# A change to a kernel

A Trainium2 kernel in Tile for eight cores. Each change is traced through the code before it is run; then its result is given, and at the end why.

## The inputs

From the reference program:

~~~python
D_MODEL = 1024
BATCH = 1
SEQ = 1024
DEPTH = 1
CTX_LEN = 256
GRID_W = 64
D_MIX = D_MODEL
D_LRU = D_MIX // 2
LRU_BLOCKS = 8
LRU_BLOCK_W = D_LRU // LRU_BLOCKS
CONV_W = 4
LRU_C = 8.0
GLA_HEADS = 4
D_GLA_V = D_MIX - D_LRU
D_GLA_K = D_GLA_V // 2
GLA_DK = D_GLA_K // GLA_HEADS
GLA_DV = D_GLA_V // GLA_HEADS
GATE_RANK = 16
GATE_TAU = 16.0
GLA_CHUNK = 64
N_EXPERTS = 32
TOP_K = 4
D_EXPERT = D_MODEL
SWIGLU_LIMIT = 7.0
SWIGLU_ALPHA = 1.702
MOE_BLOCK = 128
N_MOD = 6
DEEPNORM_ALPHA = (2.0 * DEPTH) ** 0.25
DEEPNORM_BETA = (8.0 * DEPTH) ** -0.25
LN_EPS = 1e-5
RMS_EPS = 1e-6
SPLIT_SIZES = (D_LRU, D_LRU, D_GLA_K, D_GLA_K, D_GLA_V, D_GLA_V, GATE_RANK)
D_IN = sum(SPLIT_SIZES)
SPLIT_POINTS = tuple(sum(SPLIT_SIZES[:i + 1]) for i in range(len(SPLIT_SIZES) - 1))
kernel_name = "hymba_rglru_gla_moe_dit_layer"
f32 = jnp.float32
~~~

The reference program's inputs, by name, type and shape, before any split over the cores:

~~~text
x: bfloat16 [1, 1024, 1024]
c: bfloat16 [1, 1024]
ctx: bfloat16 [1, 256, 1024]
c_ctx: bfloat16 [1024]
w_ada: bfloat16 [1, 1024, 6144]
b_ada: bfloat16 [1, 6144]
w_in: bfloat16 [1, 1024, 2576]
conv_w: bfloat16 [1, 4, 512]
conv_b: bfloat16 [1, 512]
lru_wa: bfloat16 [1, 2, 8, 64, 64]
lru_ba: bfloat16 [1, 2, 512]
lru_wx: bfloat16 [1, 2, 8, 64, 64]
lru_bx: bfloat16 [1, 2, 512]
lru_lam: bfloat16 [1, 2, 512]
gla_wa: bfloat16 [1, 2, 16, 256]
gla_ba: bfloat16 [1, 2, 256]
gla_norm_g: bfloat16 [1, 512]
w_out: bfloat16 [1, 1024, 1024]
ln1_g: bfloat16 [1, 1024]
ln1_b: bfloat16 [1, 1024]
w_router: bfloat16 [1, 1024, 32]
b_router: bfloat16 [1, 32]
w_gate: bfloat16 [1, 32, 1024, 1024]
b_gate: bfloat16 [1, 32, 1024]
w_up: bfloat16 [1, 32, 1024, 1024]
b_up: bfloat16 [1, 32, 1024]
w_down: bfloat16 [1, 32, 1024, 1024]
b_down: bfloat16 [1, 32, 1024]
ln2_g: bfloat16 [1, 1024]
ln2_b: bfloat16 [1, 1024]
~~~

## The kernel

This version passes the check below. Parts that the changes do not touch are left out, as marked.

~~~python
from contextlib import ExitStack
import concourse.bass as bass
from concourse import mybir
from concourse.masks import make_identity
from concourse.libnrt import PhysicalAddress
from concourse.replica_groups import get_dma_mask_from_physical, logical_to_physical_core_id
BF = mybir.dt.bfloat16
F32 = mybir.dt.float32
F16 = mybir.dt.float16
I32 = mybir.dt.int32
U32 = mybir.dt.uint32
A = mybir.AluOpType
AF = mybir.ActivationFunctionType
AX = mybir.AxisListType
ALPHA = 2.0 ** 0.25
GROUPS = [list(range(8))]
ALL = ("core_a", "core_b", "hbm")
def input_shard_spec():
    return {
        "w_ada": (None, None, ALL),
        "b_ada": (None, ALL),
        "conv_w": (None, None, ALL),
# ... lines 23 to 36 left out
def kernel(tc, ins, outs):
    nc = tc.nc
    V, S, G, T, SY = nc.vector, nc.scalar, nc.gpsimd, nc.tensor, nc.sync
    ET = mybir.EngineType
    es = ExitStack()
    arena = es.enter_context(tc.sbuf_pool(name="arena", bufs=1))
    per = es.enter_context(tc.sbuf_pool(name="per", bufs=1))
    dram = es.enter_context(tc.tile_pool(name="dram", bufs=1, space=bass.MemoryType.DRAM))
    names = {}
    def at(off, shape, dt, name):
        names[name] = names.get(name, 0) + 1
        return arena.tile(shape, dt, name="%s_%d" % (name, names[name]), offset=off)
    SLOT = [65536 + 16384 * i for i in range(7)]
# ... lines 50 to 55 left out
    crow = per.tile([16, 128], BF, name="crow")
    S.dma_start(out=crow[0:8, :], in_=ins["c"][0, :].rearrange("(k p) -> k p", p=128))
    S.dma_start(out=crow[8:16, :], in_=ins["c_ctx"][:].rearrange("(k p) -> k p", p=128))
    sm = per.tile([128, 6], BF, name="sm")
    S.dma_start(out=sm[:, 3:4], in_=ins["lru_lam"][0].rearrange("d (c o) -> (d c) o", o=1))
    wada = at(SLOT[0], [128, 8, 768], BF, "wada")
    wav = ins["w_ada"][0].rearrange("(k p) n -> p k n", p=128)
    for q in range(4):
        SY.dma_start(out=wada[:, 2 * q:2 * q + 2, :], in_=wav[:, 2 * q:2 * q + 2, :])
    bada = at(41728, [2, 768], BF, "bada")
    S.dma_start(out=bada[:], in_=ins["b_ada"][0:1, :].broadcast_to([2, 768]))
# ... lines 67 to 73 left out
        SY.dma_start(out=wq[:, :, o:o + 64], in_=w_in[:, bass.ds(off, 64)].rearrange("(k p) n -> p k n", p=128))
    SY.dma_start(out=wq[:, :, 256:272], in_=w_in[:, 2560:2576].rearrange("(k p) n -> p k n", p=128))
    xraw = [at(SLOT[3] + 4096 * j, [128, 2, 1024], BF, "xraw") for j in range(5)]
    def loadx(eng, j):
        src = ins["x"][0, 256 * j:256 * j + 256, :] if j < 4 else ins["ctx"][0]
        eng.dma_start(out=xraw[j][:], in_=src.rearrange("(j p) n -> p j n", p=128))
    convw = per.tile([64, 4], BF, name="convw")
    SY.dma_start(out=convw[:], in_=ins["conv_w"][0].rearrange("t c -> c t"), allow_slow_non_contiguous=True)
    gw = per.tile([33, 2, 64], BF, name="gw")
    V.memset(gw[:], 0.0)
    wrx = per.tile([128, 2, 128], BF, name="wrx")
    V.memset(wrx[:], 0.0)
    SY.dma_start(out=gw[0:16], in_=ins["gla_wa"][0].rearrange("d r k -> r d k"))
    SY.dma_start(out=gw[32:33], in_=ins["gla_ba"][0:1])
    for d in range(2):
        SY.dma_start(out=sm[64 * d:64 * d + 64, 0:1], in_=ins["conv_b"][0:1, :].rearrange("o c -> c o"))
    SY.dma_start(out=sm[:, 1:2], in_=ins["lru_ba"][0].rearrange("d (c o) -> (d c) o", o=1))
    SY.dma_start(out=sm[:, 2:3], in_=ins["lru_bx"][0].rearrange("d (c o) -> (d c) o", o=1))
# ... lines 92 to 94 left out
    xown = per.tile([128, 1024], BF, name="xown")
    SY.dma_start(out=xown[:], in_=ins["x"][0, bass.ds(pid * 128, 128), :])
    gnb = per.tile([128, 512], BF, name="gnb")
    SY.dma_start(out=gnb[:], in_=ins["gla_norm_g"][0:1, :].broadcast_to([128, 512]))
    bgr = per.tile([64, 128], BF, name="bgr")
    SY.dma_start(out=bgr[0:32, :], in_=ins["b_gate"][0].rearrange("e (k p) -> (e k) p", p=128))
    SY.dma_start(out=bgr[32:64, :], in_=ins["b_up"][0].rearrange("e (k p) -> (e k) p", p=128))
    wrt = per.tile([128, 8, 32], BF, name="wrt")
    SY.dma_start(out=wrt[:], in_=ins["w_router"][0].rearrange("(k p) n -> p k n", p=128))
    bro = per.tile([1, 32], BF, name="bro")
    SY.dma_start(out=bro[:], in_=ins["b_router"][0:1, :])
    idb = per.tile([128, 128], BF, name="idb")
    make_identity(nc, idb[:])
    epsc = per.tile([128, 6], F32, name="epsc")
    for i, v in enumerate((1e-5, 1e-6, -2.0794415416798357, 1.0)):
        V.memset(epsc[:, i:i + 1], v)
    part_i = per.tile([128, 1], I32, name="part_i")
# ... lines 112 to 114 left out
    idf = per.tile([128, 128], F32, name="idf")
    V.tensor_copy(idf[:], idb[:])
    onesb = per.tile([128, 128], BF, name="onesb")
    V.memset(onesb[:], 1.0)
    cps = pt.tile([128, 16], BF, name="cps", tag="tr")
    T.transpose(cps[:], crow[:], idb[0:16, 0:16])
    cst = per.tile([128, 3, 16], F32, name="cst")
    V.tensor_copy(cst[:, 0, :], cps[:])
    S.activation(cst[:, 1, :], cst[:, 0, :], AF.Tanh, scale=0.5)
    V.tensor_scalar(cst[:, 2, :], cst[:, 1, :], 1.0, 0.5, A.add, A.mult)
    sil = per.tile([128, 2, 8], BF, name="sil")
    V.tensor_tensor(sil[:].rearrange("p v k -> p (v k)"), cst[:, 0, :], cst[:, 2, :], A.mult)
    aps = [pp.tile([128, 512], F32, name="ap%d" % i, tag="pp") for i in range(2)]
# ... lines 128 to 132 left out
    rv = per.tile([128, 8, 4, 4], BF, name="rv")
    G.memset(rv[:], 1.0)
    smk = per.tile([128, 20, 64], BF, name="smk")
    G.memset(smk[:], 1.0)
    G.memset(smk[:, :, 0:1], 0.0)
    part_f = per.tile([128, 1], F32, name="part_f")
    V.tensor_copy(part_f[:], part_i[:])
    iota_h = per.tile([128, 1152], F16, name="iota_h")
    V.tensor_copy(iota_h[:], iota_i[:])
    trash = per.tile([128, 2, 3], F32, name="trash")
# ... lines 143 to 145 left out
    tri = per.tile([128, 128], BF, name="tri")
    V.tensor_scalar(tri[:], iota_i[:, 0:128], part_f[:], None, A.is_ge)
    jrev = per.tile([128, 128], BF, name="jrev")
    prev_ = per.tile([128, 1], F32, name="prev_")
    V.tensor_scalar(prev_[:], part_f[:], -1.0, 127.0, A.mult, A.add)
    V.tensor_scalar(jrev[:], iota_i[:, 0:128], prev_[:], None, A.is_equal)
    m0 = per.tile([128, 128], BF, name="m0")
    V.tensor_copy(m0[:], tri[:])
    V.memset(m0[0:64, 64:128], 0)
    ahi = per.tile([128, 2, 128], BF, name="ahi")
# ... lines 156 to 159 left out
    sel = per.tile([16, 8, 128], BF, name="sel")
# ... lines 161 to 174 left out
    V.tensor_tensor(modrow[:, 384:768], aps[1][0:2, 0:384], bada[:, 384:768], A.add)
    modall = at(SLOT[6] + 5120, [16, 768], F32, "modall")
    with tc.collective(replica_groups=GROUPS, shared_outs=[modall[:]], sems=1) as cc:
        (rs,) = cc.sems
        inc = cc.remote_dma_broadcast_einops(modall[:], modrow[:], remote_sem=rs, repeat="R p n -> S (R p) n")
        cc.wait_inc(rs, inc, acquire=[modall[:]], expected_ns=5000)
    for j in range(5):
        loadx(G, j)
    sp = per.tile([128, 4], F32, name="sp")
    S.preload_act_table_set("natural_log_exp_and_others")
    smf = per.tile([128, 6], F32, name="smf")
    V.tensor_copy(smf[:, 3:4], sm[:, 3:4])
    S.activation(sp[:, 0:1], smf[:, 3:4], AF.Abs)
    S.activation(sp[:, 1:2], sp[:, 0:1], AF.Exp, scale=-1.0)
    S.activation(sp[:, 3:4], sp[:, 1:2], AF.Ln, bias=epsc[:, 3:4])
    V.tensor_scalar(sp[:, 2:3], smf[:, 3:4], -1.0, 0.0, A.mult, A.max)
    kh = per.tile([128, 2], F32, name="kh")
    V.tensor_tensor(kh[:, 0:1], sp[:, 2:3], sp[:, 3:4], A.add)
    V.tensor_scalar(kh[:, 0:1], kh[:, 0:1], 4.0, None, A.mult)
    V.tensor_scalar(kh[:, 1:2], kh[:, 0:1], -1.0, None, A.mult)
    xT = at(0, [128, 8, 1280], BF, "xT")
    def xtrans(j):
        c0 = 256 + 256 * j if j < 4 else 0
        for h in range(2):
            tp = pt.tile([128, 8, 128], BF, name="tp", tag="tr")
            for k in range(8):
                T.transpose(tp[:, k, :], xraw[j][:, h, 128 * k:128 * k + 128], idb[:])
            dst = xT[:, :, c0 + 128 * h:c0 + 128 * h + 128]
            if h and j != 3:
                S.copy(dst, tp[:])
            else:
                V.tensor_copy(dst, tp[:])
    Sb = at(60032, [128, 2, 64, 19], BF, "Sb")
    G.memset(Sb[:], 0.0)
    mcp = pz.tile([128, 6, 16], F32, name="mcp", tag="pz")
    for j in range(6):
        T.transpose(mcp[:, j, :], modall[:, j * 128:j * 128 + 128], idf[0:16, 0:16])
    modb = per.tile([16, 768], BF, name="modb")
    G.tensor_copy(modb[:], modall[:])
    mcol = per.tile([128, 16, 2], F32, name="mcol")
    mc4 = mcol[:, 0:12, :].rearrange("p (r j) v -> p j r v", j=6)
    V.tensor_copy(mc4, mcp[:, :, 0:4].rearrange("p j (r v) -> p j r v", v=2))
    V.tensor_copy(mcol[:, 12:16, :], mcp[:, 0:4, 4:6])
    g2c = per.tile([128, 8], F32, name="g2c")
    V.tensor_copy(g2c[:, 0:2], mcp[:, 4:6, 12])
    V.tensor_copy(g2c[:, 2:8], mcp[:, :, 14])
    scf = per.tile([128, 8, 2], F32, name="scf")
    V.tensor_scalar(scf[:], mcol[:, 8:16, :], 1.0, None, A.add)
    shb = per.tile([128, 8, 2], BF, name="shb")
    xtrans(0)
    wsx = at(24832, [128, 8, 272], BF, "wsx")
    wsc = at(29184, [128, 8, 272], BF, "wsc")
    for k in range(8):
        V.tensor_scalar(wsx[:, k, :], wq[:, k, :], scf[:, k, 0:1], None, A.mult)
        if k == 1:
            V.tensor_copy(shb[:], mcol[:, 0:8, :])
    xtrans(1)
    cdg = at(54144, [64, 4, 2, 64], BF, "cdg")
    for tap in range(4):
        for d in range(2):
            V.tensor_scalar(cdg[:, tap, d, :], idb[0:64, 0:64], convw[:, tap:tap + 1], None, A.mult)
    pb = per.tile([128, 3, 2], F32, name="pb")
    def pbias(b, o, m):
        bp = pt.tile([128, 2], F32, name="bp", tag="tr")
        for k in range(8):
            T.matmul(bp[0:m, :], wq[:, k, o:o + m], shb[:, k, :], start=(k == 0), stop=(k == 7))
        V.tensor_copy(pb[0:m, b, :], bp[0:m, :])
    sink = dram.tile([2, 8], F32, name="sink")
    SY.dma_start(out=sink[0:1], in_=modall[0:1, 0:8])
    wg = at(SLOT[1], [128, 8, 1024], BF, "wg")
    for q in range(2):
        SY.dma_start(out=wg[:, 4 * q:4 * q + 4, 0:512], in_=w_in[512 * q:512 * q + 512, 512:1024].rearrange("(k p) n -> p k n", p=128))
        SY.dma_start(out=wg[:, 4 * q:4 * q + 4, 512:1024], in_=w_in[512 * q:512 * q + 512, 2048:2560].rearrange("(k p) n -> p k n", p=128))
    wo = at(SLOT[2], [128, 8, 1024], BF, "wo")
    for q in range(2):
        for h in range(2):
            SY.dma_start(out=wo[64 * h:64 * h + 64, 4 * q:4 * q + 4, :], in_=ins["w_out"][0, 512 * h + 256 * q:512 * h + 256 * q + 256, :].rearrange("(r p) n -> p r n", p=64))
    def load(i, chunks=8, slot=None):
        n = ("w_gate", "w_up", "w_down")[i % 3]
        w_ = at(SLOT[(3, 4, 5, 6, 0, 1, 2, 3, 4, 5, 6, 0)[i] if slot is None else slot], [128, 8, 1024], BF, "we")
        src = ins[n][0, i // 3].rearrange("(k p) n -> p k n", p=128)
        c = 8 // chunks
        for q in range(chunks):
            SY.dma_start(out=w_[:, c * q:c * q + c, :], in_=src[:, c * q:c * q + c, :])
        return w_
    WE = [load(i) for i in range(3)]
    yacc = [dram.tile([1408, 512], BF, name="yacc%d" % hf) for hf in range(2)]
    zero = per.tile([128, 512], BF, name="zero")
    G.memset(zero[:], 0.0)
    for hf in range(2):
        SY.dma_start(out=yacc[hf][0:1024, :].rearrange("(p a) n -> p a n", p=128), in_=zero[:].unsqueeze(1).broadcast_to([128, 8, 512]))
    def drow(n, off):
        t = at(off, [128, 1024], BF, n + "_b")
        SY.dma_start(out=t[:], in_=ins[n][0:1, :].broadcast_to([128, 1024]))
        return t
    chunks = ((256, 512, 0, wsx), (768, 512, 0, wsx), (0, 256, 1, wsc))
    lo, hi = slice(0, 64), slice(64, 128)
    def perm(t, c):
        return t.rearrange("p (w r) -> p r w", r=16)[:, 8 * c:8 * c + 8, :]
    def permr(t, c):
        rr = slice(15, 7, -1) if c == 0 else slice(7, None, -1)
        return t.rearrange("p (w r) -> p r w", r=16)[:, rr, ::-1]
    def nat(t):
        return t.rearrange("p (r w) -> p r w", w=64)
    def addb(eng, out, in_, b):
        if eng is V:
            V.tensor_scalar(out, in_, b, None, A.add)
        else:
            S.activation(out, in_, AF.Identity, bias=b)
    def proj(b, o, m, ci):
        c0, n, vec, w = chunks[ci]
        pj = pp.tile([128, 512], F32, name="pj", tag="pp")
        for k in range(8):
            T.matmul(pj[0:m, 0:n], w[:, k, o:o + m], xT[:, k, c0:c0 + n], start=(k == 0), stop=(k == 7))
        return pj
    def ev_alow(pj, ci):
        bias = pb[0:16, 2, chunks[ci][2]:chunks[ci][2] + 1]
        if ci < 2:
            addb(V, alow[0:16, 256 + 512 * ci:768 + 512 * ci], pj[0:16, 0:512], bias)
        else:
            addb(V, alow[0:16, 0:256], pj[0:16, 0:256], bias)
    def ev_xl(pj, ci):
        bias = pb[lo, 0, chunks[ci][2]:chunks[ci][2] + 1]
        if ci < 2:
            addb(V, xlp[:, 8 * ci:8 * ci + 8, 2:66], nat(pj[lo, 0:512]), bias)
        else:
            addb(V, xlc[:, 2:258], pj[lo, 0:256], bias)
    def ev_v(pj, ci, eng=S):
        bias = pb[hi, 0, chunks[ci][2]:chunks[ci][2] + 1]
        if ci < 2:
            addb(eng, perm(vch[:, 256:1280], ci), nat(pj[hi, 0:512]), bias)
        else:
            addb(eng, vch[:, 0:256], pj[hi, 0:256], bias)
    def ev_qk(pj, ci, t, rows, eng, half):
        bias = pb[rows, 1, chunks[ci][2]:chunks[ci][2] + 1]
        dst = slice(64 * half, 64 * half + 64)
        x = t[dst, t.shape[1] - 1024:]
        if ci < 2:
            addb(eng, (permr if half else perm)(x, ci), nat(pj[rows, 0:512]), bias)
        else:
            c = t[dst, 0:256]
            addb(eng, c[:, ::-1] if half else c, pj[rows, 0:256], bias)
    u = at(33536, [128, 1280], BF, "u")
    ti_ = at(36096, [128, 1280], BF, "ti")
    hs = at(38656, [128, 1280], BF, "hs")
    az = at(SLOT[0], [128, 1280], F32, "az")
    lag = at(SLOT[0] + 5120, [128, 1280], F32, "lag")
    bc = at(SLOT[0] + 10240, [128, 1280], F32, "bc")
    tr_ = at(SLOT[6], [128, 1280], F32, "tr")
    la_ = at(SLOT[6] + 5120, [128, 1280], F32, "la")
    a2 = at(SLOT[6] + 10240, [128, 1280], F32, "a2")
    zps = [None] * 3
    def zgate(i):
        z = pt.tile([128, 512], F32, name="z", tag="tr") if i == 0 else pz.tile([128, 512], F32, name="z", tag="pz")
        n = 256 if i == 0 else 512
        for d in range(2):
            if i == 0:
                rhs = alow[:, 0:256] if d == 0 else alow[:, 0:256][:, ::-1]
            else:
                v3 = alow[:, 256:1280].rearrange("p (r w) -> p w r", w=64)
                if d == 0:
                    rhs = v3[:, 32 * (i - 1):32 * i, :]
                else:
                    ws = slice(63, 31, -1) if i == 1 else slice(31, None, -1)
                    rhs = v3[:, ws, ::-1]
            out = z[64 * d:64 * d + 64, 0:n]
# ... lines 341 to 344 left out
    PC = ((0, 256), (256, 512), (768, 512))
    def z_abs(i):
        c0, n = PC[i]
        S.activation(az[:, c0:c0 + n], zps[i][:, 0:n], AF.Abs)
    def z_exp(i):
        c0, n = PC[i]
        S.activation(az[:, c0:c0 + n], az[:, c0:c0 + n], AF.Exp, scale=-1.0)
    def z_ln(i):
        c0, n = PC[i]
        S.activation(az[:, c0:c0 + n], az[:, c0:c0 + n], AF.Ln, bias=epsc[:, 3:4])
    def z_la(i):
        c0, n = PC[i]
        V.scalar_tensor_tensor(lag[:, c0:c0 + n], zps[i][:, 0:n], 0.0, az[:, c0:c0 + n], A.min, A.subtract)
    def z_scan(i):
        c0, n = PC[i]
        V.tensor_tensor_scan(bc[:, c0:c0 + n], smk[:].rearrange("p c j -> p (c j)")[:, c0:c0 + n], lag[:, c0:c0 + n], 0.0, A.mult, A.add)
    def conv(ci):
        c0, n, vec, w = chunks[ci]
        cv = pp.tile([128, 512], F32, name="cv", tag="pp")
        for tap in range(4):
            rhs = xlc[:, tap:tap + 256] if ci == 2 else xlp[:, 8 * ci:8 * ci + 8, tap:tap + 64]
            out = cv[:, 0:n] if ci == 2 else nat(cv[:, 0:n])
            T.matmul(out, cdg[:, tap].rearrange("p d c -> p (d c)"), rhs, start=(tap == 0), stop=(tap == 3))
        return cv
    def ev_u(cv, ci):
        c0, n, vec, w = chunks[ci]
        V.tensor_scalar(u[0:64, c0:c0 + n], cv[0:64, 0:n], smf[0:64, 0:1], None, A.add)
    def ev_ur(cv, ci, eng):
        c0, n, vec, w = chunks[ci]
        rv0 = (768, 256, 0)[ci]
        addb(eng, u[64:128, rv0:rv0 + n][:, ::-1], cv[64:128, 0:n], smf[64:128, 0:1])
    def gates(p):
        c0, n = PC[p]
        for i, dst in ((0, tr_), (1, ti_)):
            gp = pz.tile([128, 512], F32, name="gp", tag="pz")
            T.matmul(gp[:, 0:n], wrx[:, i, :], u[:, c0:c0 + n], start=True, stop=True)
            S.activation(dst[:, c0:c0 + n], gp[:, 0:n], AF.Tanh, scale=0.5, bias=hb[:, i:i + 1])
    xtrans(2)
    V.tensor_copy(smf[:, 0:3], sm[:, 0:3])
    hb = per.tile([128, 2], F32, name="hb")
    V.tensor_scalar(hb[:], smf[:, 1:3], 0.5, None, A.mult)
    for k in range(8):
        if k < 5:
            G.tensor_scalar(wsc[:, k, :], wq[:, k, :], scf[:, k, 1:2], None, A.mult)
        else:
            S.activation(wsc[:, k, :], wq[:, k, :], AF.Copy, scale=scf[:, k, 1:2])
    pbias(2, 256, 16)
    pa0 = proj(2, 256, 16, 0)
# ... lines 393 to 399 left out
    tp = pt.tile([128, 8, 128], BF, name="tp", tag="tr")
# ... lines 401 to 450 left out
    dct = per.tile([128, 20], F32, name="dct")
    dcz = per.tile([128, 20], F32, name="dcz")
# ... lines 453 to 456 left out
    pq2 = proj(1, 128, 128, 2)
    S.activation(dct[:], b3[:, :, 63], AF.Exp, scale=1.0 / 16)
    S.activation(eb2[:], bc[:], AF.Exp, scale=-1.0 / 16)
    uoT = per.tile([128, 8, 128], BF, name="uoT")
    for k in range(8):
# ... lines 462 to 465 left out
    vp = pt.tile([128, 10, 64], BF, name="vp", tag="tr")
# ... lines 467 to 479 left out
    ev_qk(pq1, 1, q2, lo, S, 1)
    dce = at(SLOT[0], [128, 64, 19], F32, "dce")
    G.tensor_copy(dce[:], dcz[:, 0:19].unsqueeze(1).broadcast_to([128, 64, 19]))
    G.tensor_scalar(ti_[:], ti_[:], 1.0, None, A.add)
    G.tensor_tensor(ti_[:], ti_[:], u[:], A.mult)
    kps = []
    for lo_, n in ((0, 8), (8, 2)):
        kp = pt.tile([128, 8, 128], BF, name="kp", tag="tr")
# ... lines 488 to 490 left out
    vr = pp.tile([128, 8, 64], F32, name="vr", tag="pp")
    T.matmul(vr[:], jrev[:], vT[:, 2:10, 0:64][:, ::-1, :], start=True, stop=True)
    vc = pp.tile([128, 2, 64], F32, name="vc", tag="pp")
    T.matmul(vc[:], jrev[:], vT[:, 0:2, 0:64][:, ::-1, :], start=True, stop=True)
    V.tensor_copy(vT[:, 2:10, 64:128], vr[:])
    V.tensor_copy(vT[:, 0:2, 64:128], vc[:])
    S.activation(eb[:], bc[:, 256:1280], AF.Exp, scale=1.0 / 16, bias=epsc[:, 2:3])
    V.tensor_tensor(qd[:], q2[:], eb[:], A.mult)
    S.activation(la_[:], tr_[:], AF.Exp, scale=kh[:, 1:2], bias=kh[:, 1:2])
    S.activation(tr_[:], tr_[:], AF.Tanh, scale=kh[:, 0:1], bias=kh[:, 0:1])
    S.activation(a2[:], la_[:], AF.Square)
    kvd = at(5120, [128, 64, 19], F32, "kvd")
    kvn = kvd[:].rearrange("p v n -> p n v")
    for g0 in (0, 8, 16):
        gn_ = min(8, 19 - g0)
        kva = pp.tile([128, 4, 64], F32, name="kva", tag="pp")
        kvb = pp.tile([128, 4, 64], F32, name="kvb", tag="pp")
# ... lines 508 to 518 left out
    for hf, d in ((0, 0), (1, 1), (0, 1), (1, 0)):
        if True:
            sc_ = pp.tile([128, 4, 128], F32, name="sc_", tag="pp")
# ... lines 522 to 531 left out
    for hf in range(2):
        gg = pz.tile([128, 512], F32, name="gg", tag="pz")
        for k in range(8):
            T.matmul(gg[:], uoT[:, k, :], wg[:, k, 512 * hf:512 * hf + 512], start=(k == 0), stop=(k == 7))
        ggs.append(gg)
    S.preload_act_table_set("sqrt_and_others")
    S.copy(gs[:], ggs[0][:])
    Sx = at(31104, [128, 64, 19], BF, "Sx")
    V.tensor_tensor_scan(Sx[:].rearrange("p v n -> p (v n)"), dce[:].rearrange("p v n -> p (v n)"), kvd[:].rearrange("p v n -> p (v n)"), 0.0, A.mult, A.add)
    for d in range(2):
        h_ = slice(64 * d, 64 * d + 64)
        V.tensor_copy(Sb[h_, d], Sx[h_])
    S.activation(a2[:], a2[:], AF.Sqrt, scale=0.0625)
    S.preload_act_table_set("exp_and_others")
    S.activation(garg[:, 1, :], ggs[1][:], AF.Tanh, scale=0.5)
    V.tensor_tensor(tr_[:], ti_[:], a2[:], A.mult)
    V.tensor_tensor_scan(hs[:], la_[:], tr_[:], 0.0, A.mult, A.add)
    ysend = at(31232, [128, 1024], BF, "ysend")
    for hf in range(2):
        op = pp.tile([128, 512], F32, name="op", tag="pp")
# ... lines 552 to 567 left out
    for hf in range(2):
        hp = pp.tile([128, 512], F32, name="hp", tag="pp")
        T.matmul(hp[0:64, :], idb[:, 0:64], hs[:, 256 + 512 * hf:768 + 512 * hf], start=True, stop=False)
        T.matmul(hp[0:64, :], idb[:, 64:128], hrev[:, 512 * hf:512 * hf + 512], start=False, stop=True)
        if hf:
            V.tensor_copy(ysend[0:64, 512:1024], hp[0:64, :])
        else:
            S.copy(ysend[0:64, 0:512], hp[0:64, :])
    S.activation(garg[:, 0, :], garg[:, 0, :], AF.Tanh, scale=0.5)
    V.scalar_tensor_tensor(gmix[:, :, 1, :], garg[:, 1, :].rearrange("p (r c) -> p r c", r=8), 1.0, ggs[1][:].rearrange("p (r c) -> p r c", r=8), A.add, A.mult)
    V.scalar_tensor_tensor(gmix[:, :, 1, :], gmix[:, :, 1, :], 0.5, gnb[:].rearrange("p (r c) -> p r c", r=8), A.mult, A.mult)
    V.scalar_tensor_tensor(gmix[:, :, 0, :], garg[:, 0, :].rearrange("p (r c) -> p r c", r=8), 1.0, gs[:].rearrange("p (r c) -> p r c", r=8), A.add, A.mult)
    for i in range(12):
        wrm = pz.tile([128, 512], F32, name="wrm", tag="pz")
        T.matmul(wrm[:], idb[:], wo[:, i % 8, 0:512], start=True, stop=True)
    gtp = pt.tile([128, 8, 128], BF, name="gtp", tag="tr")
# ... lines 584 to 593 left out
    sink3 = dram.tile([1, 8], BF, name="sink3")
    SY.dma_start(out=sink3[:], in_=yrecv[0:1, 0, 0:8])
    l1g = drow("ln1_g", 47872)
    l1b = drow("ln1_b", 49920)
    bdn = per.tile([32, 1024], BF, name="bdn")
    SY.dma_start(out=bdn[:], in_=ins["b_down"][0])
    WE += [load(3), load(4)]
    gt = at(52224, [128, 4, 384], BF, "gt")
    up = at(55296, [128, 4, 384], BF, "up")
    dT = at(58368, [128, 8, 384], BF, "dT")
    obs = []
    for i in range(6):
        t = at(36864 + 1024 * i, [128, 512], BF, "ob")
        G.memset(t[:], 0.0)
        obs.append(t)
    for t in (gt, up, dT):
        G.memset(t[:], 0.0)
    def bcast(off, nm, to=None, add=0.0, eng=None):
        t = per.tile([128, 1024], BF, name=nm) if to is None else at(to, [128, 1024], BF, nm)
        for hf in range(2):
            p_ = pp.tile([128, 512], F32, name="p_", tag="pp")
            a0 = off + 512 * hf
            while a0 < off + 512 * hf + 512:
                R = a0 // 768
                a1 = min(off + 512 * hf + 512, 768 * (R + 1))
                T.matmul(p_[:, a0 - off - 512 * hf:a1 - off - 512 * hf], sel[:, R, :], modb[:, a0 - 768 * R:a1 - 768 * R], start=True, stop=True)
                a0 = a1
            if hf and eng is None:
                V.tensor_scalar(t[:, 512 * hf:512 * hf + 512], p_[:], add, None, A.add)
            else:
                S.activation(t[:, 512 * hf:512 * hf + 512], p_[:], AF.Copy, bias=add)
        return t
    osq = at(0, [128, 8, 128], BF, "osq")
    V.tensor_tensor(osq[64:128], yrecv[64:128], yrecv[64:128], A.mult)
    ssp = pz.tile([128, 4, 128], F32, name="ssp", tag="pz")
# ... lines 629 to 634 left out
    rsf = at(8192, [128, 4, 128], F32, "rsf")
    S.activation(rsf[64:128], ssp[64:128], AF.Ln, scale=1.0 / 128, bias=epsc[64:128, 1:2])
    S.activation(rst[64:128], rsf[64:128], AF.Exp, scale=-0.5)
    yt4 = yT[:].rearrange("p (h w) t -> p h w t", w=2)
    V.tensor_tensor(yT[0:64], yrecv[0:64], gate[0:64], A.mult)
# ... lines 640 to 643 left out
    btmp = at(30720, [128, 1024], BF, "btmp")
    V.tensor_tensor(btmp[:], l1b[:], A1b[:], A.mult)
    V.tensor_tensor(B1b[:], B1b[:], btmp[:], A.add)
    V.tensor_tensor(A1b[:], A1b[:], l1g[:], A.mult)
    zp = per.tile([128, 1024], F32, name="zp")
    stt_ = per.tile([128, 2, 6], F32, name="l1st")
    for hf in range(2):
        yp = pp.tile([128, 512], F32, name="yp", tag="pp")
        for R in range(8):
            T.matmul(yp[:], yT[:, R, :], wo[:, R, 512 * hf:512 * hf + 512], start=(R == 0), stop=(R == 7))
        s_ = slice(512 * hf, 512 * hf + 512)
        V.tensor_tensor(zp[:, s_], yp[:], g1b[:, s_], A.mult)
        V.scalar_tensor_tensor(zp[:, s_], xown[:, s_], ALPHA, zp[:, s_], A.mult, A.add)
        V.bn_stats(stt_[:, hf, :], zp[:, s_])
    def rstd(st, nm, between):
        mv = per.tile([128, 4], F32, name=nm + "mv")
        V.bn_aggr(mv[:, 0:2], st[:])
        S.activation(mv[:, 2:3], mv[:, 1:2], AF.Ln, bias=epsc[:, 0:1])
        S.activation(mv[:, 2:3], mv[:, 2:3], AF.Exp, scale=-0.5)
        between(mv[:, 0:1])
        V.scalar_tensor_tensor(mv[:, 3:4], mv[:, 0:1], -1.0, mv[:, 2:3], A.mult, A.mult)
        return mv
    hx = at(6144, [128, 1024], BF, "hx")
    zn = at(8192, [128, 1024], BF, "zn")
    mv = rstd(stt_, "l1", lambda mu: V.scalar_tensor_tensor(zn[:, 0:512], zp[:, 0:512], mu, A1b[:, 0:512], A.subtract, A.mult))
    S.activation(zn[:, 512:1024], zp[:, 512:1024], AF.Identity, scale=mv[:, 2:3], bias=mv[:, 3:4])
    V.scalar_tensor_tensor(hx[:, 0:512], zn[:, 0:512], mv[:, 2:3], B1b[:, 0:512], A.mult, A.add)
    V.tensor_tensor(zn[:, 512:1024], zn[:, 512:1024], A1b[:, 512:1024], A.mult)
    V.tensor_tensor(hx[:, 512:1024], zn[:, 512:1024], B1b[:, 512:1024], A.add)
    hbuf = dram.tile([1024, 1024], BF, name="hbuf")
    w4 = at(28672, [4, 8, 128], F32, "w4")
    offs = per.tile([128, 3, 4], F32, name="offs")
    for sb in range(3):
        G.memset(offs[:, sb, :], -384.0 * sb)
    with tc.collective(replica_groups=GROUPS, shared_outs=[hbuf[:], w4[:]], sems=2) as cc:
        rh, rw = cc.sems
        inch = 0
        for c0, c1 in ((0, 512), (512, 768)):
            inch += cc.remote_dma_broadcast_einops(hbuf[:, c0:c1], hx[:, c0:c1], remote_sem=rh, repeat="R p n -> S (R p) n")
        hT = at(10240, [128, 8, 128], BF, "hT")
        tp = pt.tile([128, 8, 128], BF, name="tp", tag="tr")
# ... lines 685 to 688 left out
        lgp = pp.tile([128, 32], F32, name="lgp", tag="pp")
# ... lines 690 to 692 left out
        lg = per.tile([128, 32], F32, name="lg")
        V.tensor_copy(lg[:], lgp[:])
        m8 = per.tile([128, 8], F32, name="m8")
        V.max(m8[:], lg[:])
        nmx = per.tile([128, 2], F32, name="nmx")
        V.tensor_scalar(nmx[:, 0:1], m8[:, 0:1], -1.0, None, A.mult)
        ew = per.tile([128, 32], F32, name="ew")
        S.activation(ew[:], lg[:], AF.Exp, bias=nmx[:, 0:1])
        V.scalar_tensor_tensor(ew[:], lg[:], m8[:, 3:4], ew[:], A.is_ge, A.mult)
        V.reduce_sum(nmx[:, 1:2], ew[:], axis=AX.X)
        V.reciprocal(nmx[:, 1:2], nmx[:, 1:2])
        V.tensor_scalar(ew[:], ew[:], nmx[:, 1:2], None, A.mult)
        wTp = pt.tile([128, 128], F32, name="wTp", tag="tr")
        T.transpose(wTp[0:32, :], ew[:], idf[:])
        wT = per.tile([32, 128], F32, name="wT")
        V.tensor_copy(wT[:], wTp[0:32, :])
        incw = cc.remote_dma_broadcast_einops(w4[:], wT[:], remote_sem=rw, rearrange="R (S e) t -> S e R t")
        inch += cc.remote_dma_broadcast_einops(hbuf[:, 768:1024], hx[:, 768:1024], remote_sem=rh, repeat="R p n -> S (R p) n")
        cc.wait_inc(rw, incw, acquire=[w4[:]], expected_ns=5000)
        cc.wait_inc(rh, inch, acquire=[hbuf[:]], expected_ns=10000)
    bgp = pt.tile([128, 64], BF, name="bgp", tag="tr")
    T.transpose(bgp[:], bgr[:], idb[0:64, 0:64])
    bgc = per.tile([128, 64], F32, name="bgc")
    V.tensor_copy(bgc[:, 0:32], bgp[:, 0:32])
    V.tensor_scalar(bgc[:, 32:64], bgp[:, 32:64], 1.0, None, A.add)
    wTb = per.tile([32, 128], BF, name="wTb")
    V.tensor_copy(wTb[:], wT[:])
    g2b = bcast(5120, "g2b")
    wkp = pt.tile([128, 8, 4], F32, name="wkp", tag="tr")
    for R in range(8):
        T.transpose(wkp[:, R, :], w4[:, R, :], idf[0:4, 0:4])
    msk = per.tile([128, 8, 4], BF, name="msk")
    V.tensor_scalar(msk[:], wkp[:], 0.0, None, A.is_gt)
    pos = pp.tile([128, 8, 4], F32, name="pos", tag="pp")
# ... lines 727 to 729 left out
    cntp = pp.tile([128, 4], F32, name="cntp", tag="pp")
# ... lines 731 to 733 left out
    slot = per.tile([128, 8, 4], F32, name="slot")
    V.tensor_tensor(slot[:], pos[:], msk[:], A.mult)
    V.tensor_scalar(slot[:], slot[:], -1.0, None, A.add)
    fx = per.tile([128, 4, 3], F32, name="fx")
    gi = per.tile([128, 4, 3, 2], U32, name="gi")
    ft = per.tile([128, 2, 3], F32, name="ft")
    cnt = per.tile([128, 4], F32, name="cnt")
    cf = per.tile([128, 3, 4], F32, name="cf")
    cnti = per.tile([128, 5, 4], I32, name="cnti")
    cmx = per.tile([128, 2], F32, name="cmx")
# ... lines 744 to 749 left out
    ge = per.tile([128, 4, 32], BF, name="ge")
    slf = slot[:].rearrange("p r e -> p (r e)")
    for b in range(4):
        V.tensor_scalar(ge[:, b, :], slf, 128.0 * b, None, A.is_ge)
    bm = per.tile([128, 3, 32], BF, name="bm")
    V.tensor_tensor(bm[:], ge[:, 0:3, :], ge[:, 1:4, :], A.subtract)
    jm = per.tile([128, 32], F32, name="jm")
    V.scalar_tensor_tensor(jm[:], ge[:, 1, :], -128.0, slf, A.mult, A.add)
    V.scalar_tensor_tensor(jm[:], ge[:, 2, :], -128.0, jm[:], A.mult, A.add)
    rvb = per.tile([128, 32, 3, 4], BF, name="rvb")
    V.tensor_tensor(rvb[:], bm[:].rearrange("p b q -> p q b").unsqueeze(3).broadcast_to([128, 32, 3, 4]), rv[:].rearrange("p r e c -> p (r e) c").unsqueeze(2).broadcast_to([128, 32, 3, 4]), A.mult)
    def gather(gi_, rot=[0]):
        xgs = []
        for b in range(3):
            xg = at(12288 + 2048 * (rot[0] % 6), [128, 1024], BF, "xg")
            rot[0] += 1
            G.indirect_dma_start(out=xg[:], out_offset=None, in_=hbuf[:], in_offset=bass.IndirectOffsetOnAxis(ap=gi_[:, b, 0:1], axis=0))
            xgs.append(xg)
        return xgs
    def index_a(e):
        oh = at(43008 + 2048 * (e % 2), [128, 8, 128], BF, "oh")
        for R in range(8):
            V.tensor_scalar(oh[:, R, :], iota_h[:, 0:128], jm[:, 4 * R + e:4 * R + e + 1], None, A.is_equal)
        return oh
    def index_b(e, oh):
        ip = pz.tile([128, 3, 4], F32, name="ip", tag="pz")
        for R in range(8):
            T.matmul(ip[:].rearrange("p b c -> p (b c)"), oh[:, R, :], rvb[:, 4 * R + e, :, :].rearrange("p b c -> p (b c)"), start=(R == 0), stop=(R == 7))
        V.tensor_copy(ft[:, 0, :], ip[:, :, 0])
        V.tensor_tensor(gi[:, e, :, 0], ip[:, :, 1], ft[:, 0, :], A.add)
        V.tensor_tensor(ft[:, 0, :], ip[:, :, 1], ft[:, 0, :], A.add)
        V.tensor_tensor(ft[:, 1, :], ip[:, :, 3], trash[:, 1, :], A.mult)
        V.tensor_tensor(ft[:, 0, :], ft[:, 0, :], trash[:, 0, :], A.add)
        V.tensor_tensor(gi[:, e, :, 1], ft[:, 0, :], ft[:, 1, :], A.add)
        V.tensor_scalar(fx[:, e, :], ip[:, :, 2], 1.0 / 1.702, None, A.mult)
        return gather(gi[:, e])
    xgs = [index_b(0, index_a(0))]
    S.preload_act_table_set("silu_and_others")
    mo = ExitStack()
    mp = mo.enter_context(tc.sbuf_pool(name="mp", bufs=1))
    def index(e, sb):
        oh = at(30720, [128, 8, 384], BF, "oh")
        for R in range(8):
            V.tensor_scalar(oh[:, R, :], iota_h[:, 384 * sb:384 * sb + 384], slot[:, R, e:e + 1], None, A.is_equal)
        ip = pp.tile([128, 512], F32, name="ip", tag="pp")[:, 0:12].rearrange("p (b c) -> p b c", c=4)
        for b in range(3):
            for R in range(8):
                T.matmul(ip[:, b, :], oh[:, R, 128 * b:128 * b + 128], rv[:, R, e, :], start=(R == 0), stop=(R == 7))
        iv = mp.tile([128, 3, 4], F32, name="iv", tag="iv")
        V.tensor_copy(iv[:], ip)
        f_ = mp.tile([128, 3, 3], F32, name="f_", tag="f_")
        V.tensor_tensor(f_[:, :, 0], iv[:, :, 0], iv[:, :, 1], A.add)
        V.tensor_tensor(f_[:, :, 1], iv[:, :, 3], trash[:, 1, :], A.mult)
        V.tensor_tensor(f_[:, :, 1], f_[:, :, 1], trash[:, 0, :], A.add)
        V.tensor_tensor(f_[:, :, 1], f_[:, :, 0], f_[:, :, 1], A.add)
        w_ = mp.tile([128, 3], F32, name="w_", tag="w_")
        V.tensor_scalar(w_[:], iv[:, :, 2], 1.0 / 1.702, None, A.mult)
        g_ = mp.tile([128, 3, 2], U32, name="g_", tag="g_")
        V.tensor_copy(g_[:], f_[:, :, 0:2])
        return w_, g_
    def new_xgT(rot=[0]):
        rot[0] += 1
        return at(24576 + 6144 * (rot[0] % 2), [128, 8, 384], BF, "xgT")
    def warm(n):
        for _ in range(n):
            wrm = pz.tile([128, 512], F32, name="wrm", tag="pz")
            T.matmul(wrm[:], idb[:], zero[:], start=True, stop=True)
    def trans(xgs_, xgT, blocks):
        for b in blocks:
            tx = pt.tile([128, 8, 128], BF, name="tx", tag="tr")
            for k in range(8):
                T.transpose(tx[:, k, :], xgs_[b][:, 128 * k:128 * k + 128], idb[:])
            V.tensor_copy(xgT[:, 0:5, 128 * b:128 * b + 128], tx[:, 0:5])
            S.copy(xgT[:, 5:8, 128 * b:128 * b + 128], tx[:, 5:8])
    ENG = ((T, ET.PE), (S, ET.Activation), (V, ET.DVE))
    def setregs(ap, base):
        out = []
        for eng, et in ENG:
            _, vals = nc.values_load_multi_w_load_instructions(ap, engines=(et,), min_val=1, max_val=512, skip_runtime_bounds_check_because="clamped on the device just before")
            sr = [eng.shape_register(base + i) for i in range(len(vals))]
            eng.move_shape(sr, [[(1, n_), (1, 1), (1, 1), (1, 1)] for n_ in vals])
            out.append(sr)
        return list(zip(*out))
    def gateup(e, xgT, w1, w2, act, regs, hook=None):
        rT, rS, rV = regs
        def fin(h):
            V.tensor_scalar(up[:, h % 4, :].shape_from_register(rV), up[:, h % 4, :].shape_from_register(rV), 8.0, -6.0, A.min, A.max)
            V.tensor_tensor(act[:, h, :], up[:, h % 4, :], gt[:, h % 4, :], A.mult)
        for h in range(8):
            p1 = pp.tile([128, 512], F32, name="p1", tag="pp")
            for k in range(8):
                T.matmul(p1[:, 0:384].shape_from_register(rT), w1[:, k, 128 * h:128 * h + 128], xgT[:, k, :].shape_from_register(rT), start=(k == 0), stop=(k == 7))
            V.tensor_scalar(gt[:, h % 4, :].shape_from_register(rV), p1[:, 0:384].shape_from_register(rV), bgc[:, 8 * e + h:8 * e + h + 1], 7.0, A.add, A.min)
            p2 = pp.tile([128, 512], F32, name="p2", tag="pp")
            for k in range(8):
                T.matmul(p2[:, 0:384].shape_from_register(rT), w2[:, k, 128 * h:128 * h + 128], xgT[:, k, :].shape_from_register(rT), start=(k == 0), stop=(k == 7))
            S.activation(gt[:, h % 4, :].shape_from_register(rS), gt[:, h % 4, :].shape_from_register(rS), AF.Silu, scale=1.702)
            S.activation(up[:, h % 4, :].shape_from_register(rS), p2[:, 0:384].shape_from_register(rS), AF.Identity, bias=bgc[:, 32 + 8 * e + h:32 + 8 * e + h + 1])
            if h:
                fin(h - 1)
            if hook:
                hook(h)
        fin(7)
    prev = [[], []]
    def down(act, w3, rg, ms):
        rT, rS, rV = rg
        for m in ms:
            pd = pz.tile([128, 512], F32, name="pd", tag="pz")
            for k in range(8):
                T.matmul(pd[:, 0:384].shape_from_register(rT), w3[:, k, 128 * m:128 * m + 128], act[:, k, :].shape_from_register(rT), start=(k == 0), stop=(k == 7))
            if m % 2:
                V.tensor_scalar(dT[:, m, :].shape_from_register(rV), pd[:, 0:384].shape_from_register(rV), g2c[:, m:m + 1], None, A.mult)
            else:
                S.activation(dT[:, m, :].shape_from_register(rS), pd[:, 0:384].shape_from_register(rS), AF.Copy, scale=g2c[:, m:m + 1])
    def flush(w_, g_, hf, extra=False):
        sc = []
        for b in range(3):
            ob = obs[3 * hf + b]
            to = pt.tile([128, 4, 128], BF, name="to", tag="tr")
            for i in range(4):
                T.transpose(to[:, i, :], dT[:, 4 * hf + i, 128 * b:128 * b + 128], idb[:])
            src = to[:].rearrange("p i c -> p (i c)")
            if b % 2:
                V.tensor_scalar(ob[:], src, w_[:, b:b + 1], None, A.mult)
            else:
                S.activation(ob[:], src, AF.Copy, scale=w_[:, b:b + 1])
            sc.append(G.indirect_dma_start(out=yacc[hf][:], out_offset=bass.IndirectOffsetOnAxis(ap=g_[:, b, 1:2], axis=0), in_=ob[:], in_offset=None, compute_op=A.add).ins)
        if extra:
            return
        for b in range(3):
            for o in range(b):
                tc.declare_no_dep(sc[b], sc[o], reason="disjoint rows")
            for o in prev[hf]:
                tc.add_manual_dep(sc[b], o.name, mybir.DependencyInfo(mybir.DependencyClass.Sync, mybir.DependencyReason.DATA), reason="experts in order")
        prev[hf] = sc
    regs = setregs(cnti[0:1, 0, :], 0)
    cm = nc.values_load(cnti[0:1, 3, 0:1], min_val=0, max_val=1024, skip_runtime_bounds_check_because="a count of at most 1024 tokens")
    with tc.If(cm > 384):
        for e in range(4):
            cr = nc.values_load(cnti[0:1, 4, e:e + 1], min_val=0, max_val=1024, skip_runtime_bounds_check_because="a count of at most 1024 tokens")
            for sb in (1, 2):
                with tc.If(cr > 384 * sb):
                    w1, w2 = load(3 * e, slot=1), load(3 * e + 1, slot=2)
                    w_, g_ = index(e, sb)
                    xo = [at(6144 + 2048 * b, [128, 1024], BF, "xo") for b in range(3)]
                    for b in range(3):
                        G.indirect_dma_start(out=xo[b][:], out_offset=None, in_=hbuf[:], in_offset=bass.IndirectOffsetOnAxis(ap=g_[:, b, 0:1], axis=0))
                    xgT = at(24576, [128, 8, 384], BF, "xgT")
                    trans(xo, xgT, range(3))
                    rg = setregs(cnti[0:1, sb, e:e + 1], 16)[0]
                    act = at(0, [128, 8, 384], BF, "act")
                    gateup(e, xgT, w1, w2, act, rg)
                    w3 = load(3 * e + 2, slot=1)
                    down(act, w3, rg, range(8))
                    for hf in range(2):
                        flush(w_, g_, hf, extra=True)
    acts = [at(6144 * i, [128, 8, 384], BF, "act") for i in range(2)]
    sink2 = dram.tile([1, 8], BF, name="sink2")
    xgT = new_xgT()
    for b, n in enumerate((2, 2, 0)):
        warm(n)
        trans(xgs[0], xgT, (b,))
    warm(2)
    ohs = {}
    def hook0(h):
        if h in (0, 4):
            ohs[h // 4 + 1] = index_a(h // 4 + 1)
        if h in (2, 6):
            xgs.append(index_b(h // 4 + 1, ohs[h // 4 + 1]))
        if h == 3:
            SY.dma_start(out=sink2[:], in_=xgs[1][2][0:1, 0:8])
            WE.extend([load(5), load(6)])
    def hook1(h):
        if h == 0:
            ohs[3] = index_a(3)
        if h == 2:
            V.tensor_scalar(zp[:], zp[:], mv[:, 2:3], mv[:, 3:4], A.mult, A.add)
        if h == 4:
            V.tensor_tensor(zp[:], zp[:], l1g[:], A.mult)
        if h == 6:
            V.tensor_tensor(zp[:], zp[:], l1b[:], A.add)
    def hook2(h):
        if h in (1, 3):
            s_ = slice(256 * (h - 1), 256 * (h - 1) + 512)
            if h == 1:
                ohs["bdt"] = at(47104, [128, 1024], F32, "bdt")
            p_ = pp.tile([128, 512], F32, name="p_", tag="pp")
            T.matmul(p_[:], wTb[:], bdn[:, s_], start=True, stop=True)
            V.tensor_tensor(ohs["bdt"][:, s_], p_[:], g2b[:, s_], A.mult)
        if h == 5:
            V.scalar_tensor_tensor(zp[:], zp[:], ALPHA, ohs["bdt"][:], A.mult, A.add)
    for e in range(4):
        def hook(h, e=e):
            if e and h == 0:
                flush(fx[:, e - 1], gi[:, e - 1], 1)
            if e < 3:
                (hook0, hook1, hook2)[e](h)
        act = acts[e % 2]
        gateup(e, xgT, WE[3 * e], WE[3 * e + 1], act, regs[e], hook)
        if e == 3:
            break
        if e == 0:
            WE += [load(7), load(8)]
        if e == 1:
            WE += [load(10)]
            xgs.append(index_b(3, ohs[3]))
        xgT = new_xgT()
        trans(xgs[e + 1], xgT, range(2))
        down(act, WE[3 * e + 2], regs[e], range(4))
        trans(xgs[e + 1], xgT, range(2, 3))
        down(act, WE[3 * e + 2], regs[e], range(4, 6))
        flush(fx[:, e], gi[:, e], 0)
        down(act, WE[3 * e + 2], regs[e], range(6, 8))
        if e == 0:
            WE += [load(9)]
        if e == 1:
            WE += [load(11)]
    l2g = at(47104, [128, 1024], BF, "l2g")
    l2b = at(49152, [128, 1024], BF, "l2b")
    SY.dma_start(out=l2g[:], in_=ins["ln2_g"][0:1, :].broadcast_to([128, 1024]))
    SY.dma_start(out=l2b[:], in_=ins["ln2_b"][0:1, :].broadcast_to([128, 1024]))
    yr = [at(SLOT[1] + 8192 * hf, [128, 8, 512], BF, "yr") for hf in range(2)]
    every = [at(SLOT[2] + 8192 * hf, [128, 8, 512], BF, "every") for hf in range(2)]
    for hf in range(2):
        G.memset(every[hf][:], 0.0)
    with tc.collective(replica_groups=GROUPS, shared_outs=[t[:] for t in yr], sems=2) as cc:
        down(act, WE[11], regs[3], range(6))
        flush(fx[:, 3], gi[:, 3], 0)
        down(act, WE[11], regs[3], range(6, 8))
        flush(fx[:, 3], gi[:, 3], 1)
        incs = []
        for hf in range(2):
            incs.append(cc.remote_dma_broadcast_einops(yr[hf][:], yacc[hf][0:1024, :], remote_sem=cc.sems[hf], rearrange="R (S p) n -> S p R n"))
            for o in prev[hf]:
                tc.add_manual_dep(cc.last_trigger.ins, o.name, mybir.DependencyInfo(mybir.DependencyClass.Sync, mybir.DependencyReason.DATA), reason="all blocks are in")
        for hf in range(2):
            cc.wait_inc(cc.sems[hf], incs[hf], acquire=[yr[hf][:]], expected_ns=8000 + 3000 * hf)
    S.preload_act_table_set("natural_log_exp_and_others")
    st2 = per.tile([128, 2, 6], F32, name="l2st")
    mss = [pp.tile([128, 512], F32, name="ms", tag="pp") for hf in range(2)]
    for hf in range(2):
        T.matmul(mss[hf][:], idf[:], zp[:, 512 * hf:512 * hf + 512], start=True, stop=False)
    for hf in range(2):
        warm((16, 6)[hf])
        for R in range(8):
            T.matmul(mss[hf][:], idb[:], yr[hf][:, R, :], start=False, stop=(R == 7))
        V.bn_stats(st2[:, hf, :], mss[hf][:])
    fo = [at(12288 + 1024 * hf, [128, 512], BF, "fo") for hf in range(2)]
    mv = rstd(st2, "l2", lambda mu: V.scalar_tensor_tensor(fo[0][:], mss[0][:], mu, l2g[:, 0:512], A.subtract, A.mult))
    S.activation(fo[1][:], mss[1][:], AF.Identity, scale=mv[:, 2:3], bias=mv[:, 3:4])
    V.scalar_tensor_tensor(fo[0][:], fo[0][:], mv[:, 2:3], l2b[:, 0:512], A.mult, A.add)
    V.tensor_tensor(fo[1][:], fo[1][:], l2g[:, 512:1024], A.mult)
    V.tensor_tensor(fo[1][:], fo[1][:], l2b[:, 512:1024], A.add)
    ov = outs[0][0].rearrange("(r p) n -> p r n", p=128)
    with tc.collective(replica_groups=GROUPS, shared_outs=[t[:] for t in every], sems=2) as cc:
        for arm in tc.SwitchCoreId([ET.Pool]):
# ... lines 1006 to 1009 left out
            if r:
                to = PhysicalAddress.from_phys(phys[0], node_id=arm.node_id_4)
                for hf in range(2):
                    cc.remote_dma(every[hf][:, r, :], fo[hf][:], remote_sem=cc.sems[hf], pid=to.pnc, routing_id=to.rid, dma_engine_mask=mask[r])
            else:
                cc.wait_entry_barrier(synchronizes=[t[:] for t in every])
                for hf in range(2):
                    cc.wait_inc(cc.sems[hf], sum(m.bit_count() for m in mask[1:]), acquire=[every[hf][:]], expected_ns=3000 + 1000 * hf)
    for hf in range(2):
        S.dma_start(out=ov[:, 0, 512 * hf:512 * hf + 512], in_=fo[hf][:])
# ... lines 1020 to 1025 left out
~~~

## The check

Each version is built for the chip and then run in the instruction-level simulator with its race detector on. The run must end, and the outputs must be finite and agree with the reference within bounds. A version can fail by a data race, a semaphore race, a deadlock, NaN or inf, wrong values, a read of memory that it has not written, or a refusal by the build. The simulator fills memory that was never written with NaN and refuses most reads of bytes that still belong to an earlier tile. Tile gives a tile its slot at its first write; tiles of one tag take their slots in the order in which the code first writes them, while other ready work may be reordered; a deadlock over slots is found when the kernel is built.

## Change 1, to the kernel above

~~~diff
--- before.py
+++ after.py
@@ -882,6 +882,11 @@
             for o in prev[hf]:
                 tc.add_manual_dep(sc[b], o.name, mybir.DependencyInfo(mybir.DependencyClass.Sync, mybir.DependencyReason.DATA), reason="experts in order")
         prev[hf] = sc
+    sink2 = dram.tile([2, 8], BF, name="sink2")
+    SY.dma_start(out=sink2[0:1], in_=hbuf[0:1, 0:8])
+    WE.append(load(5))
+    SY.dma_start(out=sink2[1:2], in_=xgs[0][2][0:1, 0:8])
+    WE.append(load(6))
     regs = setregs(cnti[0:1, 0, :], 0)
     cm = nc.values_load(cnti[0:1, 3, 0:1], min_val=0, max_val=1024, skip_runtime_bounds_check_because="a count of at most 1024 tokens")
     with tc.If(cm > 384):
@@ -903,8 +908,9 @@
                     down(act, w3, rg, range(8))
                     for hf in range(2):
                         flush(w_, g_, hf, extra=True)
+        for i in (5, 6):
+            load(i)
     acts = [at(6144 * i, [128, 8, 384], BF, "act") for i in range(2)]
-    sink2 = dram.tile([1, 8], BF, name="sink2")
     xgT = new_xgT()
     for b, n in enumerate((2, 2, 0)):
         warm(n)
@@ -916,18 +922,15 @@
             ohs[h // 4 + 1] = index_a(h // 4 + 1)
         if h in (2, 6):
             xgs.append(index_b(h // 4 + 1, ohs[h // 4 + 1]))
-        if h == 3:
-            SY.dma_start(out=sink2[:], in_=xgs[1][2][0:1, 0:8])
-            WE.extend([load(5), load(6)])
     def hook1(h):
         if h == 0:
             ohs[3] = index_a(3)
         if h == 2:
-            V.tensor_scalar(zp[:], zp[:], mv[:, 2:3], mv[:, 3:4], A.mult, A.add)
+            S.activation(zp[:], zp[:], AF.Identity, scale=mv[:, 2:3], bias=mv[:, 3:4])
         if h == 4:
-            V.tensor_tensor(zp[:], zp[:], l1g[:], A.mult)
+            G.tensor_tensor(zp[:], zp[:], l1g[:], A.mult)
         if h == 6:
-            V.tensor_tensor(zp[:], zp[:], l1b[:], A.add)
+            G.tensor_tensor(zp[:], zp[:], l1b[:], A.add)
     def hook2(h):
         if h in (1, 3):
             s_ = slice(256 * (h - 1), 256 * (h - 1) + 512)
~~~

### Trace

1. The diff, hunk by hunk.
   - Hunk 1, before `regs = setregs(...)`: `sink2` becomes a [2, 8] BF DRAM tile. SY copies 8 elements of `hbuf` into row 0, then `load(5)` runs; SY copies 8 elements of `xgs[0][2]` into row 1, then `load(6)` runs. Both loads are appended to `WE`.
   - Hunk 2: `load(5)` and `load(6)` are called again at the end of `tc.If(cm > 384)`, results dropped; the old `sink2` goes.
   - Hunk 3: `hook0` loses its sink copy and its two loads. `hook1` moves the h == 2 op from V to S and the h == 4 and h == 6 ops from V to G, all on `zp` [128, 1024] F32.

2. Indices of `WE`. Before the new lines `WE` holds loads 0 to 4: three from `WE = [load(i) for i in range(3)]`, two from `WE += [load(3), load(4)]`. The appends give `WE[5]` and `WE[6]`. Expert 0 then adds 7, 8 and 9, expert 1 adds 10 and 11. Every `WE[3 * e + j]` still names its own load, because the removed `extend` held the same two.

3. Slots. The tuple `(3, 4, 5, 6, 0, 1, 2, 3, ...)` sends load 5 to SLOT[1] = 81920 and load 6 to SLOT[2] = 98304, each [128, 8, 1024] BF = 16384 bytes per partition, so they end at 98304 and 114688. Is the earlier content dead? SLOT[1] held `wg`, last read by the `gg` matmuls. SLOT[2] held `wo`, last read by the `yp` matmuls, after the `wrm` loop. Both groups stand earlier in the code, and nothing printed after them names `wg` or `wo`. The new early writes only wait for reads already issued, so this closes.

4. Reads of the sink copies. `hbuf[0:1, 0:8]` is written by the broadcast and acquired by `cc.wait_inc(rh, inch, acquire=[hbuf[:]], ...)`. `xgs[0][2]` is the third gather of `index_b(0, ...)`, at 12288 + 4096 = 16384. Both copies read written bytes, and the shapes are [1, 8] against [1, 8]. `sink2` is not read in printed code.

5. `hook1` on S. `S.activation(zp, zp, AF.Identity, scale=mv[:, 2:3], bias=mv[:, 3:4])` computes zp * rstd + (-mu * rstd), as the V op did. Both operands are [128, 1] F32, and the same form ran for `zn[:, 512:1024]`. `mv` is still the first `rstd` result here, since `mv = rstd(st2, ...)` comes after the expert loop. Identity is already used in `gateup` under the same table set. The neighbouring S work touches `gt` and `up`, not `zp`.

6. `hook1` on G. `zp` is an SBUF tile, and `l1g` and `l1b` are SBUF at 47872 and 49920, so the rule that GpSimd cannot reach PSUM is not met. Each op reads `zp` after a write by S or by G itself. The Trainium skill's GPSIMD page warns that consecutive Pool instructions are not a barrier between the Q7 cores. Here each core reads only its own 16 partitions of `zp`, and Tile emits the waits for the read after write in any case. The G neighbours are gathers and scatters, which do not name `zp`.

7. Does a later tile overwrite `l1g` while G still reads it? `bdt` at 47104 covers 4096 bytes to 51200, across `l1g` and part of `l1b`. Its first write is in `hook2` at h == 1, expert 2; the G reads are in expert 1. The old readers come first in the code, so `bdt` waits for their release and no cycle forms.

8. Now the conditional block, which also uses SLOT[1] and SLOT[2]. The first pass is e = 0, sb = 1: `w1, w2 = load(3 * e, slot=1), load(3 * e + 1, slot=2)` creates two new tiles at 81920 and 98304, then `w3 = load(3 * e + 2, slot=1)` a third at 81920. The last pass, e = 3, sb = 2, does the same. Before the change nothing live sat there: `WE[5]` and `WE[6]` were first written in `hook0` at h == 3, after the block. Now they are written before it.

9. Who reads `WE[5]` and `WE[6]`? `WE[6]` is `WE[3 * 2]`, read by `gateup` of expert 2. `WE[5]` is `WE[3 * 1 + 2]`, read by `down` of expert 1. Both reads come after the whole block.

10. Do the added calls `for i in (5, 6): load(i)` close this? They write the right bytes to the right addresses, so taken purely as memory the data would be restored. But `load` calls `at(...)`, which makes a new arena tile with a fresh name on each call, and the results are discarded. The later matmuls read the tiles held in `WE`, not the restored ones. The restoring tiles have no reader.

11. What that does to the slots. A tile is released only after all its accessors. The release of the `WE[5]` tile therefore depends on the `down` matmuls of expert 1, and that of the `WE[6]` tile on expert 2's `gateup`. The first write of `w1` at 81920 needs bytes still owned by `WE[5]`, and of `w2` at 98304 those of `WE[6]`, so each waits for such a release. Those matmuls stand after the block, and the block is scheduled as one discrete unit that outside instructions cannot enter.

12. Could the matmuls go ahead of the block? Expert 1's `down` needs `act` from `gateup` of expert 1, whose `acts[1]` at 6144 to 12288 is also the region of the block's `xo` tiles, and `acts[0]` at 0 is the block's `act`. Those come after the block's tiles in the code, and wait for their release. So the block waits for expert 1, and expert 1 for the block: a cycle.

13. Does it depend on the data? If no expert has more than 384 tokens the block is skipped at run time, but its instructions are scheduled and given slots at the build all the same. A false `cm > 384` does not remove the cycle.

14. Do other live tiles meet the block? Its tiles lie at 0, 6144, 24576 and 30720 to 36864, clear of `xgs[0]` at 12288 to 18432 and `obs` from 36864. Only slots 1 and 2 collide.

15. Weighing. The index, operand, `zp` and sink questions close. What remains is the early `WE[5]` and `WE[6]`, live across a block that allocates over them, with a reload into tiles nobody reads. If overlapping tiles were tracked by bytes alone, the reload would be right and the version would pass; under release by accessors, slot allocation should stop with a deadlock at the build, before anything is simulated. A refusal to read a superseded tile is the next possibility.

Verdict before the run: it deadlocks (chance of passing: 14 in 100).

### Result

The version deadlocked.

~~~text
concourse.bass_interp.DeadlockException: Deadlock detected!
Tile we_8_1342 (needed by I-1333, BassTileConditionalBlock from kernel.py::892) is waiting for a slot of tag 'offset=81920 bytes=16384 bufs=1 align_bytes=32' of pool 'arena' (bufs=1); all of that tag's slots are held by we_6_1271.
If the tiles on a line above must be live at the same time, raise bufs= for their tag or give some of them another tag.
If tiles on the same bytes must be live at the same time, give one of them other bytes, for example with offset= or a larger ring window.
Core 0, ins I-5032, InstMatmult from kernel.py::816 deadlocked waiting for instruction I-4491, InstMatmult from kernel.py::859 to start in instruction I-5032
Core 0, ins I-5032, InstMatmult from kernel.py::816 deadlocked waiting for instruction I-3109, InstMatmult from kernel.py::859 to start in instruction I-5032
Core 0, ins I-5032, InstMatmult from kernel.py::816 deadlocked waiting for instruction I-1333, BassTileConditionalBlock from kernel.py::892 to start in instruction I-5032
Core 0, ins I-5034, InstMatmult from kernel.py::816 deadlocked waiting for instruction I-5032, InstMatmult from /op
~~~

## Trying a fix

Steps 8 to 11 found it: `we_8_1342` is the block's first `w1`, wanting offset 81920; `we_6_1271` is `WE[5]`, kept for `down` at line 859. One repair that keeps the early loads has spill weights and reloads written into the live tiles themselves, since all seven slots are occupied. The message is cut.

~~~diff
--- before.py
+++ after.py
@@ -250,7 +250,7 @@
         for h in range(2):
             SY.dma_start(out=wo[64 * h:64 * h + 64, 4 * q:4 * q + 4, :], in_=ins["w_out"][0, 512 * h + 256 * q:512 * h + 256 * q + 256, :].rearrange("(r p) n -> p r n", p=64))
-    def load(i, chunks=8, slot=None):
+    def load(i, chunks=8, into=None):
         n = ("w_gate", "w_up", "w_down")[i % 3]
-        w_ = at(SLOT[(3, 4, 5, 6, 0, 1, 2, 3, 4, 5, 6, 0)[i] if slot is None else slot], [128, 8, 1024], BF, "we")
+        w_ = into if into is not None else at(SLOT[(3, 4, 5, 6, 0, 1, 2, 3, 4, 5, 6, 0)[i]], [128, 8, 1024], BF, "we")
         src = ins[n][0, i // 3].rearrange("(k p) n -> p k n", p=128)
         c = 8 // chunks
@@ -895,5 +895,5 @@
             for sb in (1, 2):
                 with tc.If(cr > 384 * sb):
-                    w1, w2 = load(3 * e, slot=1), load(3 * e + 1, slot=2)
+                    w1, w2 = load(3 * e, into=WE[5]), load(3 * e + 1, into=WE[6])
                     w_, g_ = index(e, sb)
                     xo = [at(6144 + 2048 * b, [128, 1024], BF, "xo") for b in range(3)]
@@ -905,10 +905,10 @@
                     act = at(0, [128, 8, 384], BF, "act")
                     gateup(e, xgT, w1, w2, act, rg)
-                    w3 = load(3 * e + 2, slot=1)
+                    w3 = load(3 * e + 2, into=WE[5])
                     down(act, w3, rg, range(8))
                     for hf in range(2):
                         flush(w_, g_, hf, extra=True)
         for i in (5, 6):
-            load(i)
+            load(i, into=WE[i])
     acts = [at(6144 * i, [128, 8, 384], BF, "act") for i in range(2)]
     xgT = new_xgT()
~~~

The block no longer asks for a tile in slots 1 and 2, so its wait on a later release is gone. Its loads become ordinary rewrites of `WE[5]` and `WE[6]`, ordered against the matmuls by the tile's access history, and the final reloads restore the right weights. No bytes are added. The remaining risks are another fault hidden behind the deadlock, in the sink copies or the Pool operations on `zp`; both trace cleanly, so passing is likely. Chance of passing: 84 in 100.

The patched version passed the check.

The pass confirms that the deadlock is gone with the early loads and the moved `zp` operations kept; the patched version was not run on a chip. The patch cures the fault. Where the block is taken, `WE[5]` and `WE[6]` are overwritten and loaded again. The result does not show whether that branch ran, and no hunk was tested alone.

## Why change 1 failed

A tile placed by offset holds its bytes until its last use, and Tile keeps the first writes of overlapping tiles in program order. A conditional block is scheduled as one unit, so it cannot wait for a reader that itself has to follow it. Before the change, `hook0` first wrote loads 5 and 6 at h == 3, after the block, so the block's own tiles in those two slots were finished by then.

On a chip. The build stops while the instructions are being ordered, so no program exists and nothing reaches a chip.

The trace in hindsight. Steps 8 to 12 decided it.

Step 3 is incomplete rather than wrong: it tests SLOT[1] and SLOT[2] only against earlier users, and step 8 adds the block. Step 12 infers the return edge from `acts` and `xo`. The message shows a matmul of `warm` waiting for the block, not one of expert 1, so that link rests on the code and not on the printed message.

Step 14's "Only slots 1 and 2 collide" holds for the tiles it lists.

Step 15's doubt about tracking "by bytes alone" is settled by the message: the slot is held by a tile. The patched version keeps the reload and directs it to the tiles that are read later.

To carry over. When a load is moved ahead of a conditional block, check whether the block makes new tiles on any of the same bytes while the moved tile still has readers after the block; a reload there helps only if it, and the block's own writes to those bytes, go into the very tile that those readers name.
